# A change to a kernel

A Trainium2 kernel in Tile for eight cores. Each change is traced through the code before it is run; then its result is given, and at the end why.

## The inputs

From the reference program:

~~~python
D_MODEL = 1024
BATCH = 1
SEQ = 1024
DEPTH = 2
CHUNK = 64
HEAD_DIM = 64
A_Q_HEADS = 6
A_KV_HEADS = 2
A_GROUP = A_Q_HEADS // A_KV_HEADS
WINDOW = 128
A_PREV_CHUNKS = WINDOW // CHUNK - 1
A_BAND = (A_PREV_CHUNKS + 1) * CHUNK
B_HEADS = 6
B_QK_DIM = 32
B_V_DIM = 2 * B_QK_DIM
Q_BLOCK = 128
POOL_WINDOWS = (2, 4, 8, 16)
C_GROUPS = len(POOL_WINDOWS)
C_GROUP_DIM = 64
A_WIDTH = A_Q_HEADS * HEAD_DIM
B_WIDTH = B_HEADS * B_V_DIM
C_WIDTH = C_GROUPS * C_GROUP_DIM
MIX_WIDTH = A_WIDTH + B_WIDTH + C_WIDTH
IN_SPLITS = (A_Q_HEADS * HEAD_DIM, A_KV_HEADS * HEAD_DIM, A_KV_HEADS * HEAD_DIM,
             B_HEADS * 2 * B_QK_DIM, B_HEADS * 2 * B_QK_DIM, B_WIDTH, C_WIDTH)
IN_WIDTH = sum(IN_SPLITS)
IN_OFFSETS = tuple(int(v) for v in np.cumsum(IN_SPLITS)[:-1])
N_REL_BUCKETS = 32
REL_MAX_DISTANCE = 128
N_ATTN_HEADS = A_Q_HEADS + B_HEADS
D_FF = 2816
CONV_WIDTH = 3
LN_EPS = 1e-5
SUBLN_EPS = 1e-5
NEG_INF = -1e30
ALPHA = (2 * DEPTH) ** 0.25
def setup_float32(seed: int = 0) -> dict:
    key = jax.random.key(0)
    ks = jax.random.split(key, 24)
    f32 = jnp.float32
    nrm = lambda k, shape, sc: jax.random.normal(k, shape, f32) * sc
    return {
        'x': nrm(ks[0], (BATCH, SEQ, D_MODEL), 1.0),
        'w_in': nrm(ks[1], (DEPTH, D_MODEL, IN_WIDTH), D_MODEL ** -0.5),
        'a_sink': nrm(ks[2], (DEPTH, A_Q_HEADS), 0.5),
        'lam_q1': nrm(ks[3], (DEPTH, B_QK_DIM), 0.1),
        'lam_k1': nrm(ks[4], (DEPTH, B_QK_DIM), 0.1),
        'lam_q2': nrm(ks[5], (DEPTH, B_QK_DIM), 0.1),
        'lam_k2': nrm(ks[6], (DEPTH, B_QK_DIM), 0.1),
        'b_subln_g': 1.0 + nrm(ks[7], (DEPTH, B_V_DIM), 0.02),
        'c_pool_w': nrm(ks[8], (DEPTH, C_GROUPS, C_GROUP_DIM, C_GROUP_DIM), C_GROUP_DIM ** -0.5),
        'c_scale': 1.0 + nrm(ks[9], (DEPTH, C_WIDTH), 0.1),
        'w_o': nrm(ks[10], (DEPTH, MIX_WIDTH, D_MODEL), BETA * MIX_WIDTH ** -0.5),
        'ln1_g': 1.0 + nrm(ks[11], (DEPTH, D_MODEL), 0.02),
        'ln1_b': nrm(ks[12], (DEPTH, D_MODEL), 0.02),
        'w_up': nrm(ks[13], (DEPTH, D_MODEL, 2 * D_FF), D_MODEL ** -0.5),
        'conv_w': nrm(ks[14], (DEPTH, CONV_WIDTH, 2 * D_FF), CONV_WIDTH ** -0.5),
        'conv_b': nrm(ks[15], (DEPTH, 2 * D_FF), 0.02),
        'w_down': nrm(ks[16], (DEPTH, D_FF, D_MODEL), BETA * D_FF ** -0.5),
        'ln2_g': 1.0 + nrm(ks[17], (DEPTH, D_MODEL), 0.02),
        'ln2_b': nrm(ks[18], (DEPTH, D_MODEL), 0.02),
        'rel_bias': nrm(ks[19], (N_REL_BUCKETS, N_ATTN_HEADS), 0.5),
    }
def setup_float32(seed=0):
    import zlib
    import numpy as np
    out = dict(_drawn_inputs(seed))
    spreads = {}
    factors = {'a_sink': 8.0,
     'lam_q1': 8.0,
     'lam_k1': 3.223,
     'lam_q2': 3.785,
     'lam_k2': 3.257,
     'b_subln_g': 8.0,
     'conv_b': 6.463}
    for name, (base, spread) in spreads.items():
        noise = np.random.default_rng([zlib.crc32(name.encode()), seed]).standard_normal(out[name].shape)
        drawn = base * np.exp(spread * noise) if base else spread * noise
        out[name] = jnp.asarray(drawn.astype(out[name].dtype))
    for name, factor in factors.items():
        out[name] = (out[name] * factor).astype(out[name].dtype)
    return out
def setup_inputs():
    return {k: jnp.asarray(v).astype(jnp.bfloat16) for k, v in setup_float32(0).items()}
~~~

## The kernel

This version passes the check below. Parts that the changes do not touch are left out, as marked.

~~~python
import math
from contextlib import ExitStack
import numpy as np
import concourse.bass as bass
from concourse import mybir
from concourse.kernels.custom_comms.operand import DstId, remote_transfer
from concourse.libnrt import PhysicalAddress, get_dma_mask_from_physical, logical_to_physical_core_id
BF = mybir.dt.bfloat16
F32 = mybir.dt.float32
AF = mybir.ActivationFunctionType
ALU = mybir.AluOpType
AX = mybir.AxisListType
# ... lines 13 to 17 left out
ALPHA = 4.0 ** 0.25
# ... lines 19 to 28 left out
def _consts():
    import ml_dtypes
    bf = ml_dtypes.bfloat16
    ident = np.eye(128, dtype=np.float32)
    anti = np.zeros((128, 128), np.float32)
# ... lines 34 to 46 left out
    flag = np.zeros((2, 128, 3), np.float32)
    flag[1, :, 0] = 1.0
    flag[0, :, 1] = 1.0
    flag[0, :, 2] = NEG
    return np.concatenate([ident, anti, oh, two], 1).astype(bf), flag, cnt.reshape(2, 128, 256)
def kernel(tc, ins, outs):
# ... lines 53 to 57 left out
    pid = nc.partition_id()
    prev = (pid + 7) % 8
    notfirst = (pid + 7) // 8
    with (
        tc.sbuf_pool(name="const", bufs=1) as cp,
        tc.sbuf_pool(name="w", bufs=1) as wp,
        tc.sbuf_pool(name="act", bufs=1) as ap,
        tc.sbuf_pool(name="work", bufs=2) as wk,
        tc.sbuf_pool(name="small", bufs=4) as sm,
        tc.psum_pool(name="ps", bufs=1) as pp,
        tc.tile_pool(name="dram", bufs=1, space=bass.MemoryType.DRAM) as dp,
        tc.manual_schedule(engines=ENG),
    ):
        def bank(b, nb=1, dt=F32):
            n = 512 * nb * (1 if dt == F32 else 2)
            return pp.tile([128, n], dt, name=f"b{b}", tag=f"b{b}_{nb}_{dt}", offset=2048 * b)
        class Coll:
            def __init__(self, outs_, sems):
                self.st, self.outs, self.got = ExitStack(), outs_, set()
                self.cc = self.st.enter_context(tc.collective(replica_groups=GROUP, shared_outs=outs_, sems=sems))
            def send(self, i, src, **kw):
                self.cc.remote_dma_broadcast_einops(self.outs[i], src, remote_sem=self.cc.sems[i], **kw)
            def acquire(self, i):
                self.got.add(i)
                self.cc.wait_inc(self.cc.sems[i], 16, acquire=[self.outs[i]])
            def close(self):
                for i in range(len(self.outs)):
                    if i not in self.got:
# ... lines 86 to 94 stand in the diff
        ids = cp.tile([128, 704], BF, name="ids")
        nc.scalar.dma_start(out=ids[:], in_=d_id[:, :])
        oh = ids[0:32, 256:640]
# ... lines 98 to 104 stand in the diff
            src = ins["w_in"][l].rearrange("(k p) n -> p k n", p=128)
# ... lines 106 to 115 stand in the diff
        warmj = cp.tile([128, 512], BF, name="junk")
        nc.vector.memset(warmj[:].bitcast(F32), 0.0)
        sq_.dma_start(out=rb15[:], in_=ins["rel_bias"][15:16, :].to_broadcast([128, 12]))
# ... lines 119 to 125 stand in the diff
        wbd = cp.tile([128, 2, 2, 128], BF, name="wbd")
        nc.vector.memset(wbd[:].rearrange("p a b c -> p (a b c)").bitcast(F32), 0.0)
# ... lines 128 to 133 stand in the diff
            for i in range(2):
                nc.sync.dma_start(out=wbd[64 * i:64 * i + 64, :, :, 64 * i:64 * i + 64].rearrange("p l t d -> p (l t) d"),
                              in_=ins["c_pool_w"][:, :, :, :].rearrange("l (t g) c d -> g c (l t) d", g=2)[i])
            nc.sync.dma_start(out=rows[64:68, :], in_=ins["c_scale"][:, :].rearrange("l (k p) -> (l k) p", p=128))
            nc.sync.dma_start(out=rows[68:70, 0:64], in_=ins["b_subln_g"][:, :])
            nc.sync.dma_start(out=rows[68:70, 64:128], in_=ins["b_subln_g"][:, :])
            for i, n in enumerate(("ln1_g", "ln1_b", "ln2_g", "ln2_b")):
                nc.sync.dma_start(out=rows[16 * i:16 * i + 16, :], in_=ins[n][:, :].rearrange("l (k p) -> (l k) p", p=128))
        gB = cp.tile([128, 1024], BF, name="gB")
        bB = cp.tile([128, 1024], BF, name="bB")
        def load_late():
            for gu in range(2):
                off = pid * 352 + 2816 * gu
                nc.sync.dma_start(out=cvr[0:6, 352 * gu:352 * gu + 352],
                                  in_=ins["conv_w"][:, :, :].rearrange("l i n -> (l i) n")[:, bass.ds(off, 352)])
                nc.sync.dma_start(out=cvr[6:8, 352 * gu:352 * gu + 352], in_=ins["conv_b"][:, bass.ds(off, 352)])
            nc.sync.dma_start(out=gB[:], in_=ins["ln2_g"][1:2, :].to_broadcast([128, 1024]))
            nc.sync.dma_start(out=bB[:], in_=ins["ln2_b"][1:2, :].to_broadcast([128, 1024]))
        def gate(dst, after):
            nc.gpsimd.tensor_copy(dst, after)
        def load_wo(l, after):
            wo = wp.tile([128, 8, 1024], BF, name="w_o", tag="w_o")
            gate(wo[:, 0, 0:1], after)
            nc.sync.dma_start(out=wo[:], in_=ins["w_o"][l].rearrange("(k p) n -> p k n", p=128))
            return wo
        def load_wu(l):
            wu = wp.tile([128, 8, 704], BF, name="w_up", tag="w_up")
            src = ins["w_up"][l].rearrange("(k p) n -> p k n", p=128)
# ... lines 162 to 165 left out
        def load_wd(l, after):
            wd = wp.tile([128, 3, 1024], BF, name="w_dn", tag="w_dn")
            gate(wd[:, 0, 0:1], after)
            nc.sync.dma_start(out=wd[:, 0:2, :], in_=ins["w_down"][l, 0:256, :].rearrange("(k p) n -> p k n", p=128))
            nc.sync.dma_start(out=wd[0:96, 2, :], in_=ins["w_down"][l, 256:352, :])
            return wd
        w_o, w_u, w_d = {}, {}, {}
# ... lines 173 to 179 left out
        qbp = cp.tile([128, 6, 2, 2, 64], BF, name="qbp")
        nc.vector.memset(qbp[:].rearrange("p a b c d -> p (a b c d)").bitcast(F32), 0.0)
        akx = cp.tile([128, 2, 2, 384], BF, name="akx")
        nc.vector.memset(akx[:].rearrange("p a b c -> p (a b c)").bitcast(F32), 0.0)
# ... lines 184 to 186 left out
        def warm(n, b=7):
            p = bank(b)
            for _ in range(n):
                nc.tensor.matmul(p[:], junk[:, 0:128], junk[:], start=True, stop=True)
        def table(f):
            nc.scalar.activation(tiny[:, 1:2], tiny[:, 0:1], f)
        def transpose_in(src, evac, b0):
            for j in range(4):
                p = bank(b0[j], 1, BF)
                for k in (2 * j, 2 * j + 1):
                    nc.tensor.transpose(p[:, (k - 2 * j) * 128:(k - 2 * j + 1) * 128], src[k // 4][:, k % 4 * 128:(k % 4 + 1) * 128], ident)
# ... lines 198 to 221 stand in the diff
        tmpl = ap.tile([128, 2048], BF, name="tmpl", tag="xb")
        neg2 = float(np.array([NEG, NEG], dtype=c_id.dtype).view(np.float32)[0])
        nc.gpsimd.memset(tmpl[:, 0:1024].bitcast(F32), 0.0)
        nc.gpsimd.memset(tmpl[:, 1024:1472].bitcast(F32), neg2)
        rbf = cp.tile([128, 6], F32, name="rbf")
        nc.vector.tensor_copy(rbf[:], rb15[:, 6:12])
# ... lines 228 to 247 stand in the diff
            p = bank(7, 1, BF)
            nc.tensor.transpose(p[:, 0:70], rows[:, :], ident[0:70, 0:70])
            nc.vector.tensor_copy(vec[:], p[:, 0:70])
            nc.vector.tensor_scalar_mul(vec[:, 64:68], vec[:, 64:68], 1.0 / ALPHA)
            for l in range(2):
                nc.vector.tensor_scalar_mul(vec[:, 68 + l:69 + l], vec[:, 68 + l:69 + l],
                                            8.0 * (1.0 - lam_init[l]) / ALPHA)
        cv = cp.tile([128, 2, 3, 8], F32, name="cv")
        def conv_params():
            p = bank(6, 1, BF)
            for gu in range(2):
                for t, (o, n) in enumerate(FT):
                    i = gu * 3 + t
                    nc.tensor.transpose(p[0:n, i * 8:i * 8 + 8], cvr[:, 352 * gu + o:352 * gu + o + n], ident[0:8, 0:8])
            pv = p[:, 0:48].rearrange("p (g t c) -> p g t c", g=2, t=3)
            nc.vector.tensor_copy(cv[:, :, 0:2, :], pv[:, :, 0:2, :])
            nc.vector.tensor_copy(cv[0:96, :, 2, :], pv[0:96, :, 2, :])
# ... lines 265 to 267 left out
        def lam_params():
            for i in range(2):
                nc.vector.tensor_tensor(out=lt[:, i], in0=lams[:, 2 * i], in1=lams[:, 2 * i + 1], op=ALU.mult)
            nc.vector.tensor_reduce(out=ls[:], in_=lt[:], axis=AX.X, op=ALU.add)
# ... lines 272 to 283 left out
        def layer_norm(z):
# ... lines 285 to 288 left out
            nc.vector.scalar_tensor_tensor(out=rs[:, 1:2], in0=mv[:, 0:1], scalar=-1.0, in1=rs[:, 0:1],
                                           op0=ALU.mult, op1=ALU.mult)
            return mv, rs
        def normed(z, rs, dt):
            n = [wk.tile([128, 512], dt, name=f"nrm{h}", tag=f"nrm{h}", bufs=1) for h in range(2)]
            for i, (t, c0, w_) in enumerate(z):
                dst = n[c0 // 512][:, c0 % 512:c0 % 512 + w_]
                if i == 0:
                    nc.scalar.activation(dst, t[:, 0:w_], AF.Identity, bias=rs[:, 1:2], scale=rs[:, 0:1])
                else:
                    nc.vector.tensor_scalar(dst, t[:, 0:w_], rs[:, 0:1], rs[:, 1:2], op0=ALU.mult, op1=ALU.add)
            return n
        def ln_T(z, gcol, bcol, warmup, bs):
            mv, rs = layer_norm(z)
            warm(warmup)
            n = normed(z, rs, BF)
            xt = ap.tile([128, 8, 128], BF, name="xT", tag="xT", bufs=2)
            def ev(p, j):
                for k in (2 * j, 2 * j + 1):
                    src = p[:, (k - 2 * j) * 128:(k - 2 * j + 1) * 128]
                    g, b = vec[:, gcol + k:gcol + k + 1], vec[:, bcol + k:bcol + k + 1]
                    if j % 2:
                        nc.vector.tensor_scalar(xt[:, k, :], src, g, b, op0=ALU.mult, op1=ALU.add)
                    else:
                        nc.scalar.activation(xt[:, k, :], src, AF.Identity, bias=b, scale=g)
            transpose_in(n, ev, bs)
            return xt
        def residual(z, xt):
            for t, c0, w_ in z:
                for k in range(c0 // 128, (c0 + w_) // 128):
                    nc.tensor.matmul(t[:, k * 128 - c0:k * 128 - c0 + 128], xt[:, k, :], ident, start=(k * 128 == c0), stop=False,
# ... lines 320 to 403 stand in the diff
            s8 = wk.tile([128, 2, 80], F32, name="s8")
            s16 = wk.tile([128, 2, 80], F32, name="s16")
            mean = wk.tile([128, 2, 2, 64], F32, name="mean")
            yc = wk.tile([128, 2, 128], BF, name="yc")
            mi = misc[:, 0:256].rearrange("p (t s k) -> p t s k", t=2, s=2)
            eng = nc.gpsimd
            def ts(a):
# ... lines 411 to 420 stand in the diff
                    eng.tensor_add(s8[:, :, 7:80], s4[:, 1, :, 7:80], s4[:, 1, :, 3:76])
                elif part == 2:
                    eng.tensor_add(s16[:, :, 15:80], s8[:, :, 15:80], s8[:, :, 7:72])
                    eng.tensor_mul(mean[0:64, 0], s2[0:64, 0, :, 16:80], mi[0:64, 0])
                    eng.tensor_mul(mean[64:128, 0], s4[64:128, 0, :, 16:80], mi[64:128, 0])
                elif part == 3:
# ... lines 427 to 446 stand in the diff
                    nc.tensor.matmul(o, ident, biasA[:, h, 0:129], start=True, stop=False, skip_group_check=True)
# ... lines 448 to 464 stand in the diff
            sB = sm.tile([128, 12], F32, name="sB")
            rB = sm.tile([128, 12], F32, name="rB")
            ss = sm.tile([128, 6], F32, name="ss")
            S, E, W, D = {}, {}, {}, {}
            def qk(i):
                h, lo = i // 2, i % 2
                S[i] = bank(3) if lo else bank(0, 2)
                for hf in range(2 - lo):
                    c0 = h // 2 * 128 + 64 * hf
                    nc.tensor.matmul(S[i][:, hf * 512:(hf + 1) * 512], qbp[:, h, 1 - lo].rearrange("p m q -> p (m q)"),
                                     kvall[:, 0, :, c0:c0 + 64], start=True, stop=True)
            def score(i):
                n = 512 if i % 2 else 1024
                sb_ = wk.tile([128, 1024], F32, name="sb_", tag="hc", bufs=3)
                nc.vector.tensor_tensor_reduce(out=sb_[:, 0:n], in0=S[i][:], in1=biasB[:, i // 2, 1024 - n:1024], scale=-1.0, scalar=3.0e38,
                                               op0=ALU.add, op1=ALU.min, accum_out=nmB[:, i:i + 1])
                S[i] = sb_
            def expo(i):
                n = 512 if i % 2 else 1024
                E[i] = wk.tile([128, 1024], BF, name=f"e{i % 2}", tag=f"ho{i % 2}")
                o, e = E[i][:, 0:n], S[i][:, 0:n]
# ... lines 486 to 488 left out
            def recip(h):
                nc.vector.reciprocal(rB[:, 2 * h:2 * h + 2], sB[:, 2 * h:2 * h + 2])
            def diag(h, e):
                D[h] = wk.tile([128, 2, 64], BF, name="dg")
                e.tensor_tensor(out=D[h][:], in0=twl[:, l, :].unsqueeze(1).to_broadcast([128, 2, 64]),
# ... lines 494 to 506 left out
            def pv_mm(h):
                for r in range(8):
                    nc.tensor.matmul(OB(h), wsb[h % 2][:, r, :], kvall[:, 1, r, h * 64:h * 64 + 64], start=(r == 0), stop=(r == 7),
                                     skip_group_check=True)
            oBs = wk.tile([128, 384], BF, name="oBs")
            jk = wk.tile([128, 64], F32, name="jk")
# ... lines 513 to 520 left out
            def rms_b(j):
                if j == 2:
                    nc.scalar.mul(oBs[:, 320:384], OB(5), ss[:, 5:6])
                    nc.vector.tensor_scalar_mul(oBs[:, 256:320], OB(4), ss[:, 4:5])
                    return
                nc.vector.tensor_tensor(out=oBs[:, 128 * j:128 * j + 128].rearrange("p (h d) -> p h d", h=2),
                                        in0=oB[:, 128 * j:128 * j + 128].rearrange("p (h d) -> p h d", h=2),
                                        in1=ss[:, 2 * j:2 * j + 2].unsqueeze(2).to_broadcast([128, 2, 64]), op=ALU.mult)
            def rms_c(j):
                p = bank(7, 1, BF)
                nc.tensor.transpose(p[:, 0:128], oBs[:, j * 128:(j + 1) * 128], ident)
                nc.scalar.activation(mixT[:, 3 + j, :], p[:, 0:128], AF.Copy, scale=vec[:, 68 + l:69 + l])
            def proj_o(ks):
                for h in range(2):
                    for k in ks:
                        nc.tensor.matmul(z[h][0][:], mixT[:, k, :], w_o[l][:, k, h * 512:(h + 1) * 512],
# ... lines 537 to 579 stand in the diff
                    nc.tensor.matmul(p[:, t * 128:(t + 1) * 128], wbd[:, l, t, :], yc[:, t, :], start=True, stop=True)
                return p
            def c_ev(p):
                for t in range(2):
                    nc.scalar.activation(mixT[:, 6 + t, :], p[:, t * 128:(t + 1) * 128], AF.Copy,
                                         scale=vec[:, 64 + 2 * l + t:65 + 2 * l + t])
            oB = bank(6)
            for h in range(1, 6):
# ... lines 588 to 592 left out
                    qk(2 * h + 2)
                if h >= 2:
                    evac1(h - 2)
                    evac0(h - 2)
                if h == 5:
# ... lines 598 to 608 stand in the diff
                if h == 3:
                    square(0)
# ... lines 611 to 650 stand in the diff
            rms_b(2)
            rms_c(1)
            proj_o((3,))
            rms_c(2)
            proj_o((4,))
            proj_o((5,))
            table(AF.Silu)
            x1T = ln_T(z, 8 * l, 16 + 8 * l, 10, (2, 3, 4, 5))
            for i in range(4):
                xcc.send(i, x1T[:, 2 * i:2 * i + 2, :].rearrange("p k s -> p (k s)"), repeat="R p f -> S p R f")
            xcc.close()
            if l == 0:
                conv_params()
            warm(9)
            if l == 0:
                w_o[1] = load_wo(1, xl[3][:, 0, 0:1])
            wu, wd = w_u[l], w_d[l]
# ... lines 668 to 670 left out
            rss = [rbuf[:, 8 * c0:8 * (c0 + cn)].rearrange("p (r f) -> p r f", r=8) for c0, cn in PIECES]
            ycc = Coll(rss, len(PIECES))
            tiles = [(t, gu) for t in range(3) for gu in range(2)]
            hb = {tg: (6, 0, 2, 4, 6, 0)[i] for i, tg in enumerate(tiles)}
            def up_mm(hp, t, gu, ks, hfs=(0, 1)):
                o, n = FT[t]
                for hf in hfs:
                    dst = hp[hf][0:n, :] if t == 2 else hp[0:n, hf * 512:(hf + 1) * 512]
# ... lines 679 to 764 left out
            for pi, (c0, cn) in enumerate(PIECES):
# ... lines 766 to 768 left out
                for r0_ in range(0, 8, per):
# ... lines 770 to 777 left out
                    for q0, y in ys:
                        if pi == 0 and q0 < 3 * per:
                            down_mm(q0, y, per, c0, cn, (2,))
                        dst = snd[:, q0:q0 + per, :].rearrange("p r f -> p (r f)")
# ... lines 782 to 800 left out
            if l == 0:
                kvs = open_kv()
                xT = ln_T(z, 32 + 8 * l, 48 + 8 * l, 10, (5, 6, 0, 1))
            else:
# ... lines 805 to 829 left out
                for arm in tc.SwitchCoreId([mybir.EngineType.Pool]):
                    r, dst = arm.logical % 8, phys(arm, 0)
                    pa = PhysicalAddress.from_phys(dst)
                    for q in range(NP):
                        fcc.cc.remote_dma_fused([remote_transfer(
                            dst_ids=[DstId(rid=pa.rid, pnc=pa.pnc)],
                            dma_engine_mask=get_dma_mask_from_physical(arm.pa.phys, dst),
                            remote_sem=fcc.cc.sems[q].sem, src=yo[:, 1024 // NP * q:1024 // NP * (q + 1)],
                            dst=yall[:, q, r, :])])
                    if r == 0:
                        n_inc = sum(bin(get_dma_mask_from_physical(phys(arm, q), dst)).count("1") for q in range(8))
                        for q in range(NP):
                            fcc.cc.wait_inc(fcc.cc.sems[q], n_inc, acquire=[yall[:, q]])
# ... lines 843 to 849 left out
~~~

## The check

Each version is built for the chip and then run in the instruction-level simulator with its race detector on. The run must end, and the outputs must be finite and agree with the reference within bounds. A version can fail by a data race, a semaphore race, a deadlock, NaN or inf, wrong values, a read of memory that it has not written, or a refusal by the build. The simulator fills memory that was never written with NaN and refuses most reads of bytes that still belong to an earlier tile. Tile gives a tile its slot at its first write; tiles of one tag take their slots in the order in which the code first writes them, while other ready work may be reordered; a deadlock over slots is found when the kernel is built. The race detector takes semaphore waits and drains, with what follows from them, as order. Queue order serves between TensorE's matmuls and transposes, except in the row-tile case below; on another engine it does not order a compute instruction's write after an earlier compute instruction's read, whatever the distance. It also counts as data races, when nothing orders them, two engines on one PSUM bank and 32-partition quadrant, reads included; two matmuls from different row tiles of one tiling mode into one bank and quadrant; and two Pool instructions in which different Q7 cores both read or both write the same 16 partitions, the cores being counted from each operand's start partition. A wait on an engine's compute instruction covers its earlier compute instructions. Most reads of SBUF or PSUM bytes last written under another tensor's name are refused, padding included.

## Change 1, to the kernel above

~~~diff
--- before.py
+++ after.py
@@ -86,9 +86,10 @@
                         self.acquire(i)
                 self.st.close()
         def open_kv():
-            halall = ap.tile([128, 8, 320], BF, name="halall")
+            halall = ap.tile([128, 8, 256], BF, name="halall")
+            halc = ap.tile([128, 8, 64], BF, name="halc")
             kvall = ap.tile([128, 2, 8, 384], BF, name="kvall", tag="xa")
-            return halall, kvall, Coll([halall[:], kvall[:, 0], kvall[:, 1]], 3)
+            return halall, halc, kvall, Coll([kvall[:, 0], kvall[:, 1], halc[:], halall[:]], 4)
         kvs = open_kv()
         rb = cp.tile([32, 12], BF, name="rb")
         nc.scalar.dma_start(out=rb[:], in_=ins["rel_bias"][:, :])
@@ -98,7 +99,7 @@
         two = ids[:, 640:704]
         ident, anti = ids[:, 0:128], ids[0:64, 128:256]
         x_sb = ap.tile([128, 1024], BF, name="x_sb", tag="mixT")
-        WG = ((384, 640), (1792, 2048), (1024, 1408), (1408, 1792), (0, 384), (640, 1024))
+        WG = ((1024, 1408), (640, 1024), (1408, 1792), (1792, 2048), (384, 640), (0, 384))
         def load_win(l, groups=WG, w=None):
             if w is None:
                 w = wp.tile([128, 8, 2048], BF, name="w_in", tag="w_in")
@@ -106,10 +107,9 @@
             for a, b in groups:
                 nc.sync.dma_start(out=w[:, :, a:b], in_=src[:, :, a:b])
             return w
-        w_in = {0: load_win(0, WG[:1])}
         for s in range(2):
             nc.sync.dma_start(out=x_sb[64 * s:64 * s + 64], in_=ins["x"][0, bass.ds(pid * 64 + 512 * s, 64), :])
-        load_win(0, WG[1:3], w_in[0])
+        w_in = {0: load_win(0, WG[:3])}
         flag = cp.tile([128, 3], F32, name="flag")
         sq_ = nc.gpsimd
         rb15 = cp.tile([128, 12], BF, name="rb15")
@@ -119,7 +119,6 @@
         nc.gpsimd.dma_start(out=flag[:], in_=d_flag[bass.ds(notfirst, 1), :, :].rearrange("o p f -> p (o f)"))
         misc = cp.tile([128, 256], F32, name="misc")
         sink = cp.tile([128, 2, 6], BF, name="sink")
-        nc.sync.dma_start(out=sink[:], in_=ins["a_sink"][:, :].unsqueeze(0).to_broadcast([128, 2, 6]))
         lams = cp.tile([128, 4, 2, 32], BF, name="lams")
         rows = cp.tile([70, 128], BF, name="rows")
         cvr = cp.tile([8, 704], BF, name="cvr")
@@ -128,6 +127,7 @@
         def load_lams():
             nc.gpsimd.dma_start(out=misc[:], in_=d_misc[bass.ds(notfirst, 1), :, :].rearrange("o p f -> p (o f)"))
         def load_lam():
+            nc.sync.dma_start(out=sink[:], in_=ins["a_sink"][:, :].unsqueeze(0).to_broadcast([128, 2, 6]))
             for i, n in enumerate(("lam_q1", "lam_k1", "lam_q2", "lam_k2")):
                 nc.sync.dma_start(out=lams[:, i], in_=ins[n][:, :].unsqueeze(0).to_broadcast([128, 2, 32]))
         def load_rows():
@@ -198,24 +198,23 @@
                 evac(p, j)
         table(AF.Exp)
         warm(5)
-        xT = ap.tile([128, 8, 128], BF, name="xT", tag="xT", bufs=2)
-        def ev0(p, j):
-            dst = xT[:, 2 * j:2 * j + 2, :].rearrange("p k s -> p (k s)")
-            (nc.scalar.copy if j % 2 else nc.vector.tensor_copy)(dst, p[:, 0:256])
-        transpose_in((x_sb[:, 0:512], x_sb[:, 512:1024]), ev0, (0, 1, 2, 3))
         p = bank(6)
         nc.tensor.matmul(p[0:12, 0:384], rb[:], oh, start=True, stop=True)
         lsb = cp.tile([12, 384], BF, name="lsb")
         nc.vector.tensor_copy(lsb[:], p[0:12, 0:384])
         ldr = dp.tile([12, 384], BF, name="ldr")
         nc.sync.dma_start(out=ldr[:], in_=lsb[:])
-        load_win(0, WG[3:4], w_in[0])
         near = ap.tile([64, 12, 192], BF, name="near", tag="actT")
         lap = ldr[:]
         def load_near(h0):
             nc.sync.dma_start(out=near[:, h0:h0 + 6], in_=bass.AP(lap.tensor, lap.offset + 64 + h0 * 384, [[1, 64], [384, 6], [1, 192]]))
-        load_near(0)
         load_near(6)
+        load_lam()
+        xT = ap.tile([128, 8, 128], BF, name="xT", tag="xT", bufs=2)
+        def ev0(p, j):
+            dst = xT[:, 2 * j:2 * j + 2, :].rearrange("p k s -> p (k s)")
+            (nc.scalar.copy if j % 2 else nc.vector.tensor_copy)(dst, p[:, 0:256])
+        transpose_in((x_sb[:, 0:512], x_sb[:, 512:1024]), ev0, (0, 1, 2, 3))
         warm(4)
         biasA = cp.tile([128, 6, 132], BF, name="biasA")
         biasB = cp.tile([128, 6, 1024], BF, name="biasB")
@@ -228,20 +227,22 @@
         def bias_far():
             for h in range(6):
                 nc.vector.tensor_scalar_add(biasB[:, h, :], tmpl[:, bass.ds((7 - pid) * 64, 1024)], rbf[:, h:h + 1])
-        def near_mm(g, h):
-            p = bank((4, 5, 7)[g])
-            nc.tensor.matmul(p[:, 0:384], anti, near[:, h:h + 2, :], start=True, stop=True)
-            return p[:, 0:384].rearrange("p (a b) -> p a b", a=2)
-        def bias_a():
-            for g in range(3):
-                p, hh = near_mm(g, 2 * g), slice(2 * g, 2 * g + 2)
-                nc.vector.tensor_copy(biasA[64:128, hh, 0:128], p[64:128, :, 64:192])
-                nc.vector.tensor_copy(biasA[0:64, hh, 0:64], p[0:64, :, 128:192])
-                nc.vector.tensor_scalar_add(biasA[0:64, hh, 64:128], p[0:64, :, 64:128], flag[0:64, 2:3])
+        def bias_a_mm(g):
+            n = 4 - 2 * g
+            p = bank(7)
+            nc.tensor.matmul(p[:, 0:128 * n], anti, near[:, 4 * g:4 * g + n, 64:192], start=True, stop=True)
+            return p[:, 0:128 * n].rearrange("p (a b) -> p a b", a=n)
+        def bias_a_ev(g, p):
+            hh = slice(4 * g, 6 if g else 4)
+            nc.vector.tensor_copy(biasA[64:128, hh, 0:128], p[64:128])
+            nc.scalar.copy(biasA[0:64, hh, 0:64], p[0:64, :, 64:128])
+            nc.vector.tensor_scalar_add(biasA[0:64, hh, 64:128], p[0:64, :, 0:64], flag[0:64, 2:3])
         def bias_b():
             for g in range(3):
-                p = near_mm(g, 6 + 2 * g)
-                nc.vector.tensor_copy(biasB[:, 2 * g:2 * g + 2, bass.ds(pid * 64 + 384, 192)], p)
+                p = bank((4, 5, 7)[g])
+                nc.tensor.matmul(p[:, 0:384], anti, near[:, 6 + 2 * g:8 + 2 * g, :], start=True, stop=True)
+                nc.vector.tensor_copy(biasB[:, 2 * g:2 * g + 2, bass.ds(pid * 64 + 384, 192)],
+                                      p[:, 0:384].rearrange("p (a b) -> p a b", a=2))
         vec = cp.tile([128, 70], F32, name="vec")
         lam_init = [0.8 - 0.6 * math.exp(-0.3 * l) for l in range(2)]
         def vec_params():
@@ -320,84 +321,105 @@
                                      skip_group_check=True)
         for l in range(2):
             w = w_in[l]
-            HK, HV, HC = 0, 128, 256
-            KT, VB = 0, 384
-            hal = ap.tile([128, 320], BF, name="hal")
-            kv = ap.tile([128, 768], BF, name="kv")
+            hal = ap.tile([128, 256], BF, name="hal")
+            hcs_ = ap.tile([128, 64], BF, name="halcs")
+            kv = ap.tile([128, 2, 384], BF, name="kv")
+            cx = wk.tile([128, 2, 2, 80], F32, name="cx")
+            vpx = ap.tile([128, 2, 128], BF, name="vpx")
+            qa = ap.tile([128, 3, 128], BF, name="qa")
+            halall, halc, kvall, cc = kvs
+            P = {}
             def projT(dst, cols):
                 for k in range(8):
                     nc.tensor.matmul(dst, cols(k), xT[:, k, :], start=(k == 0), stop=(k == 7))
             def projR(dst, a, b):
                 for k in range(8):
                     nc.tensor.matmul(dst, xT[:, k, :], w[:, k, a:b], start=(k == 0), stop=(k == 7))
-            p = bank(6)
-            projT(p[:, 0:128], lambda k: w[:, k, 384:512])
-            projR(p[:, 128:256], 512, 640)
-            nc.vector.tensor_copy(hal[:, HK:HK + 256], p[:, 0:256])
-            cx = wk.tile([128, 2, 2, 80], F32, name="cx")
-            p = bank(7)
-            for j in range(2):
-                projT(p[:, j * 128:(j + 1) * 128], lambda k: w[:, k, 1792 + 128 * j:1920 + 128 * j])
-            pv = p[:, 0:256].rearrange("p (t s k) -> p t s k", t=2, s=2)
-            nc.vector.tensor_copy(hal[:, HC:HC + 64].rearrange("p (s t k) -> p t s k", s=2, t=2), pv[:, :, :, 48:64])
-            nc.scalar.copy(cx[:, :, :, 16:80], pv)
-            halall, kvall, cc = kvs
-            cc.send(0, hal[:], repeat="R p f -> S p R f")
+            def proj3(p, c0):
+                for j in range(3):
+                    projT(p[:, j * 128:(j + 1) * 128], lambda k: w[:, k, c0 + 128 * j:c0 + 128 + 128 * j])
+            def v_proj():
+                p = bank(2)
+                projR(p[:, 0:384], 1408, 1792)
+                nc.scalar.copy(kv[:, 1], p[:, 0:384])
+                cc.send(1, kv[:, 1], repeat="R p f -> S p R f")
+            def kva_mm(b=7):
+                p = P["kva"] = bank(b)
+                projT(p[:, 0:128], lambda k: w[:, k, 384:512])
+                projR(p[:, 128:256], 512, 640)
+            def kva_ev():
+                nc.vector.tensor_copy(hal[:], P["kva"][:, 0:256])
+                cc.send(3, hal[:], repeat="R p f -> S p R f")
+                for g in range(2):
+                    for e in range(2):
+                        nc.gpsimd.tensor_copy(akx[64 * e:64 * e + 64, g, e, :].rearrange("p (s k) -> p s k", s=2)[:, :, 0:64],
+                                              hal[64 * g:64 * g + 64, 0:128].rearrange("p (s k) -> p s k", s=2))
+                nc.gpsimd.tensor_copy(vpx[0:64, 0, :], hal[0:64, 128:256])
+                nc.gpsimd.tensor_copy(vpx[64:128, 1, :], hal[64:128, 128:256])
+            def c_mm_(b=7):
+                p = P["c"] = bank(b)
+                for j in range(2):
+                    projT(p[:, j * 128:(j + 1) * 128], lambda k: w[:, k, 1792 + 128 * j:1920 + 128 * j])
+            def c_ev_():
+                pv = P["c"][:, 0:256].rearrange("p (t s k) -> p t s k", t=2, s=2)
+                nc.vector.tensor_copy(hcs_[:].rearrange("p (s t k) -> p t s k", s=2, t=2), pv[:, :, :, 48:64])
+                nc.scalar.copy(cx[:, :, :, 16:80], pv)
+                cc.send(2, hcs_[:], repeat="R p f -> S p R f")
+            def qa_mm():
+                p = P["qa"] = bank(7)
+                proj3(p, 0)
+            def qa_ev():
+                nc.vector.tensor_scalar_mul(qa[:].rearrange("p a b -> p (a b)"), P["qa"][:, 0:384], 0.125)
+            hflat = halall[:].rearrange("p r f -> p (r f)")
+            hcflat = halc[:].rearrange("p r f -> p (r f)")
+            def halo():
+                cc.acquire(3)
+                cc.close()
+                for g in range(2):
+                    for e in range(2):
+                        src = hflat[64 * g:64 * g + 64]
+                        nc.gpsimd.tensor_copy(akx[64 * e:64 * e + 64, g, e, 64:128], src[:, bass.ds(prev * 256, 64)])
+                        nc.gpsimd.tensor_copy(akx[64 * e:64 * e + 64, g, e, 128:192], src[:, bass.ds(prev * 256 + notfirst * 64, 64)])
+                hv = bass.ds(prev * 256 + 128, 128)
+                nc.gpsimd.tensor_copy(vpx[64:128, 0, :], hflat[0:64, hv])
+                nc.gpsimd.tensor_scalar_mul(vpx[0:64, 1, :], hflat[64:128, hv], flag[64:128, 0:1])
+                nc.vector.scalar_tensor_tensor(out=vpx[0:64, 1, :], in0=hflat[0:64, hv], scalar=flag[0:64, 1:2],
+                                               in1=vpx[0:64, 1, :], op0=ALU.mult, op1=ALU.add)
+                nc.gpsimd.tensor_copy(biasA[:, :, 128], sink[:, l, :])
+            p = bank(2)
+            proj3(p, 1024)
+            nc.scalar.copy(kv[:, 0], p[:, 0:384])
+            cc.send(0, kv[:, 0], repeat="R p f -> S p R f")
             if l == 0:
-                gate(w[:, 0, 0:1], hal[:, 0:1])
-                gate(w[:, 0, 640:641], hal[:, 0:1])
-                load_win(0, WG[4:], w)
-                load_lam()
+                gate(w[:, 0, 1792:1793], kv[:, 0, 0:1])
+                load_win(0, WG[3:4], w)
                 bias_far()
-            for g in range(2):
-                for e in range(2):
-                    nc.gpsimd.tensor_copy(akx[64 * e:64 * e + 64, g, e, :].rearrange("p (s k) -> p s k", s=2)[:, :, 0:64],
-                                          hal[64 * g:64 * g + 64, HK:HK + 128].rearrange("p (s k) -> p s k", s=2))
-            vpx = ap.tile([128, 2, 128], BF, name="vpx")
-            nc.gpsimd.tensor_copy(vpx[0:64, 0, :], hal[0:64, HV:HV + 128])
-            nc.gpsimd.tensor_copy(vpx[64:128, 1, :], hal[64:128, HV:HV + 128])
-            if l == 0:
-                warm(9, 3)
-            p = bank(0)
-            for j in range(3):
-                projT(p[:, j * 128:(j + 1) * 128], lambda k: w[:, k, 1024 + 128 * j:1152 + 128 * j])
-            nc.vector.tensor_copy(kv[:, KT:KT + 384], p[:, 0:384])
-            cc.send(1, kv[:, KT:KT + 384], repeat="R p f -> S p R f")
-            def v_proj():
-                p = bank(1 + l)
-                projR(p[:, 0:384], 1408, 1792)
-                nc.scalar.copy(kv[:, VB:VB + 384], p[:, 0:384])
-                cc.send(2, kv[:, VB:VB + 384], repeat="R p f -> S p R f")
-                cc.close()
-            if l == 0:
-                v_proj()
-                load_lams()
-                bias_a()
-                bias_b()
-            else:
-                cc.acquire(0)
-                cc.acquire(1)
-            hflat = halall[:].rearrange("p r f -> p (r f)")
-            hk = ap.tile([128, 128], BF, name="hk")
-            nc.vector.tensor_copy(hk[:, 0:64], hflat[:, bass.ds(prev * 320, 64)])
-            nc.vector.tensor_copy(hk[:, 64:128], hflat[:, bass.ds(prev * 320 + notfirst * 64, 64)])
-            for g in range(2):
-                for e in range(2):
-                    nc.vector.tensor_copy(akx[64 * e:64 * e + 64, g, e, 64:192], hk[64 * g:64 * g + 64, :])
-            hv = bass.ds(prev * 320 + HV, 128)
-            nc.vector.tensor_copy(vpx[64:128, 0, :], hflat[0:64, hv])
-            nc.vector.tensor_scalar_mul(vpx[0:64, 1, :], hflat[64:128, hv], flag[64:128, 0:1])
-            nc.vector.scalar_tensor_tensor(out=vpx[0:64, 1, :], in0=hflat[0:64, hv], scalar=flag[0:64, 1:2],
-                                           in1=vpx[0:64, 1, :], op0=ALU.mult, op1=ALU.add)
-            nc.vector.tensor_copy(biasA[:, :, 128], sink[:, l, :])
             wsb = [wk.tile([128, 8, 128], BF, name="ws", tag="sg") for _ in range(2)]
             for t in wsb:
                 nc.gpsimd.memset(t[64:128, :, 0:64], 0.0)
-            qa = ap.tile([128, 3, 128], BF, name="qa")
-            p = bank(2)
-            for j in range(3):
-                projT(p[:, j * 128:(j + 1) * 128], lambda k: w[:, k, 128 * j:128 * j + 128])
-            nc.scalar.mul(qa[:].rearrange("p a b -> p (a b)"), p[:, 0:384], 0.125)
+            p = bank(3)
+            proj3(p, 640)
+            for b in range(4):
+                o = qbp[32 * b:32 * b + 32].rearrange("p (j h) s m q -> p j h s m q", h=2)[:, :, b // 2, :, b % 2, :]
+                i_ = p[32 * b:32 * b + 32, 0:384].rearrange("p (j s q) -> p j s q", j=3, s=2)
+                if b % 2:
+                    nc.vector.tensor_scalar_mul(o, i_, 32.0 ** -0.5)
+                else:
+                    nc.scalar.mul(o, i_, 32.0 ** -0.5)
+            if l == 0:
+                bias_b()
+                v_proj()
+                gate(w[:, 0, 384:385], kv[:, 1, 0:1])
+                load_win(0, WG[4:5], w)
+                load_near(0)
+                load_win(0, WG[5:], w)
+                load_lams()
+            else:
+                kva_mm(6)
+                c_mm_(7)
+                kva_ev()
+                c_ev_()
+            cc.acquire(0)
             mixT = ap.tile([128, 8, 128], BF, name="mixT", tag="mixT")
             s2 = wk.tile([128, 2, 2, 80], F32, name="s2")
             s4 = wk.tile([128, 2, 2, 80], F32, name="s4")
@@ -411,10 +433,11 @@
                 return a[:].rearrange("p t s k -> p (t s) k")
             def pool_c(part):
                 if part == 0:
-                    eng.tensor_scalar_mul(cx[:, :, 0, 0:16], hflat[:, bass.ds(prev * 320 + HC, 32)].rearrange("p (t k) -> p t k", t=2),
+                    cc.acquire(2)
+                    eng.tensor_scalar_mul(cx[:, :, 0, 0:16], hcflat[:, bass.ds(prev * 64, 32)].rearrange("p (t k) -> p t k", t=2),
                                           flag[:, 0:1])
                     eng.tensor_copy(cx[:, :, 1, 0:16],
-                                    hflat[:, bass.ds(prev * 320 + notfirst * 32 + HC, 32)].rearrange("p (t k) -> p t k", t=2))
+                                    hcflat[:, bass.ds(prev * 64 + notfirst * 32, 32)].rearrange("p (t k) -> p t k", t=2))
                     eng.tensor_add(ts(s2)[:, :, 1:80], ts(cx)[:, :, 1:80], ts(cx)[:, :, 0:79])
                 elif part == 1:
                     eng.tensor_add(ts(s4)[:, :, 3:80], ts(s2)[:, :, 3:80], ts(s2)[:, :, 1:78])
@@ -427,20 +450,11 @@
                     eng.tensor_mul(mean[0:64, 1], s8[0:64, :, 16:80], mi[0:64, 1])
                     eng.tensor_mul(mean[64:128, 1], s16[64:128, :, 16:80], mi[64:128, 1])
                     eng.tensor_sub(yc[:].rearrange("p t (s k) -> p (t s) k", s=2), ts(mean), ts(cx)[:, :, 16:80])
-            p = bank(3)
-            for j in range(3):
-                projT(p[:, j * 128:(j + 1) * 128], lambda k: w[:, k, 640 + 128 * j:768 + 128 * j])
-            qn = ap.tile([128, 3, 128], BF, name="qn")
-            nc.vector.tensor_scalar_mul(qn[:].rearrange("p a b -> p (a b)"), p[:, 0:384], 32.0 ** -0.5)
-            for b in range(4):
-                e = nc.vector if b < 2 else nc.gpsimd
-                e.tensor_copy(qbp[32 * b:32 * b + 32].rearrange("p (j h) s m q -> p j h s m q", h=2)[:, :, b // 2, :, b % 2, :],
-                              qn[32 * b:32 * b + 32].rearrange("p j (s q) -> p j s q", s=2))
             nmA = sm.tile([128, 6], F32, name="nmA")
             sA = sm.tile([128, 6], F32, name="sA")
             pA = ap.tile([128, 6, 132], BF, name="pA")
-            for g in range(2):
-                s = bank(4 + g)
+            def log_mm(g):
+                s = P["log"] = bank(7)
                 for j in range(3):
                     h = 3 * g + j
                     o = s[:, j * 132:j * 132 + 129]
@@ -448,17 +462,18 @@
                     for u in range(2):
                         nc.tensor.matmul(o[64 * u:64 * u + 64, 0:128], qa[:, h // 2, 64 * u:64 * u + 64],
                                          akx[:, g, h % 2, 128 * u:128 * u + 128], start=False, stop=True, skip_group_check=True)
-                sv = s[:, 0:396].rearrange("p (j m) -> p j m", j=3)[:, :, 0:129]
+            def log_ev(g):
+                sv = P["log"][:, 0:396].rearrange("p (j m) -> p j m", j=3)[:, :, 0:129]
                 nc.vector.tensor_reduce(out=nmA[:, 3 * g:3 * g + 3], in_=sv, axis=AX.X, op=ALU.max, negate=True)
                 for j in range(3):
                     h = 3 * g + j
                     nc.scalar.activation(pA[:, h, 0:129], sv[:, j, :], AF.Exp, bias=nmA[:, h:h + 1],
                                          accum_out=sA[:, h:h + 1])
-            if l == 0:
+            def loads():
                 load_rows()
-                w_o[0] = load_wo(0, kvall[:, 1, 0, 0:1])
+                w_o[0] = load_wo(0, hal[:, 0:1])
                 w_u[0] = load_wu(0)
-                w_d[0] = load_wd(0, kvall[:, 1, 0, 0:1])
+                w_d[0] = load_wd(0, hal[:, 0:1])
                 load_late()
                 w_in[1] = load_win(1)
             nmB = sm.tile([128, 12], F32, name="nmB")
@@ -537,43 +552,66 @@
                                          start=False, stop=(k == 5), skip_group_check=True)
             rA = sm.tile([128, 6], F32, name="rA")
             oAs = wk.tile([128, 384], BF, name="oAs")
-            pts = bank(6, 1, BF)
             ptS = wk.tile([128, 768], BF, name="ptS", bufs=1)
             def a_tr():
+                pts = P["pts"] = bank(7, 1, BF)
                 for h in range(6):
                     nc.tensor.transpose(pts[:, h * 128:(h + 1) * 128], pA[:, h, 0:128], ident)
+            def a_tr_ev():
+                nc.vector.tensor_copy(ptS[:], P["pts"][:, 0:768])
+                nc.vector.reciprocal(rA[:], sA[:])
             def a_pv():
+                oA = P["oA"] = bank(7)
                 for h in range(6):
                     for u in range(2):
                         nc.tensor.matmul(oA[64 * u:64 * u + 64, h * 64:h * 64 + 64], ptS[:, h * 128 + 64 * u:h * 128 + 64 * u + 64],
                                          vpx[:, u, h // 3 * 64:h // 3 * 64 + 64], start=True, stop=True, skip_group_check=True)
+            def a_pv_ev():
+                nc.vector.tensor_tensor(out=oAs[:].rearrange("p (h d) -> p h d", h=6),
+                                        in0=P["oA"][:, 0:384].rearrange("p (h d) -> p h d", h=6),
+                                        in1=rA[:].unsqueeze(2).to_broadcast([128, 6, 64]), op=ALU.mult)
+            def a_oT():
+                p = P["oT"] = bank(7, 1, BF)
+                for j in range(3):
+                    nc.tensor.transpose(p[:, j * 128:(j + 1) * 128], oAs[:, j * 128:(j + 1) * 128], ident)
+            def a_oT_ev():
+                nc.scalar.mul(mixT[:, 0:3, :].rearrange("p a b -> p (a b)"), P["oT"][:, 0:384], 1.0 / ALPHA)
+            def F(f, *a):
+                return lambda: f(*a)
+            def bam(g):
+                P["ba"] = bias_a_mm(g)
+            def bae(g):
+                bias_a_ev(g, P["ba"])
+            if l == 0:
+                sched = {
+                    (1, 1): [c_mm_], (2, 0): [c_ev_],
+                    (3, 0): [kva_mm], (3, 1): [kva_ev, loads, F(pool_c, 0), F(bam, 0)],
+                    (4, 0): [F(bae, 0), F(bam, 1)], (4, 1): [F(bae, 1), F(pool_c, 1), qa_mm],
+                    (5, 0): [qa_ev, halo, F(pool_c, 2), F(log_mm, 0)], (5, 1): [F(log_ev, 0), F(log_mm, 1)],
+                }
+                tail = [[F(log_ev, 1), F(pool_c, 3)], [a_tr, a_tr_ev], [a_pv, a_pv_ev], [a_oT, a_oT_ev]]
+            else:
+                sched = {
+                    (1, 0): [qa_mm], (1, 1): [qa_ev, halo, F(pool_c, 0), F(log_mm, 0)],
+                    (2, 0): [F(log_ev, 0), F(log_mm, 1)], (2, 1): [F(log_ev, 1), F(pool_c, 1)],
+                    (3, 0): [a_tr, a_tr_ev], (3, 1): [a_pv, F(pool_c, 2)], (4, 0): [a_pv_ev, a_oT], (4, 1): [a_oT_ev, F(pool_c, 3)],
+                }
+                tail = [[], [], [], []]
+            def slot(h, u):
+                for f in sched.get((h, u), [F(warm, 1)] if h < 5 else []):
+                    f()
             qk(0)
             qk(1)
-            a_tr()
+            if l == 1:
+                v_proj()
             score(0)
             expo(0)
             score(1)
             expo(1)
-            nc.vector.tensor_copy(ptS[:], pts[:, 0:768])
-            oA = bank(7)
             if l == 0:
                 lam_params()
             qk(2)
-            a_pv()
-            if l == 1:
-                v_proj()
-            else:
-                warm(2, 2)
-            nc.vector.reciprocal(rA[:], sA[:])
-            nc.vector.tensor_tensor(out=oAs[:].rearrange("p (h d) -> p h d", h=6),
-                                    in0=oA[:, 0:384].rearrange("p (h d) -> p h d", h=6),
-                                    in1=rA[:].unsqueeze(2).to_broadcast([128, 6, 64]), op=ALU.mult)
-            pool_c(0)
             qk(3)
-            p = bank(2, 1, BF)
-            for j in range(3):
-                nc.tensor.transpose(p[:, j * 128:(j + 1) * 128], oAs[:, j * 128:(j + 1) * 128], ident)
-            nc.scalar.mul(mixT[:, 0:3, :].rearrange("p a b -> p (a b)"), p[:, 0:384], 1.0 / ALPHA)
             def c_mm():
                 p = bank(7)
                 for t in range(2):
@@ -598,11 +636,12 @@
                     z = [(bank(0), 0, 512), (bank(1), 512, 512)]
                     residual(z, xT)
                 combine(h - 1)
-                if h < 5:
-                    warm(1)
+                slot(h, 0)
+                if h == 2:
+                    cc.acquire(1)
                 if h >= 2:
                     pv_mm(h - 2)
-                if h == 5:
+                if h == 5 and l == 1:
                     proj_o((0, 1))
                 score(2 * h + 1)
                 expo(2 * h + 1)
@@ -611,40 +650,50 @@
                     square(1)
                     if l == 0:
                         vec_params()
-                if h == 2:
-                    xlb = ap.tile([128, 4, 8, 256], BF, name="xlb", tag="xb")
-                    xl = [xlb[:, i] for i in range(4)]
-                    xcc = Coll(xl, 4)
                 if h < 5:
                     qk(2 * h + 3)
-                    warm(1)
-                if h < 4:
-                    pool_c(h)
+                slot(h, 1)
                 if h == 3 and l == 1:
                     w_d[1] = load_wd(1, kvall[:, 1, 0, 0:1])
                 if h == 4:
                     rms_a(0)
+            xlb = ap.tile([128, 4, 8, 256], BF, name="xlb", tag="xb")
+            xl = [xlb[:, i] for i in range(4)]
+            xcc = Coll(xl, 4)
+            def tl(i):
+                for f in tail[i]:
+                    f()
             evac1(4)
             recip(5)
+            tl(0)
             diag(5, nc.vector)
             evac0(4)
             square(2)
             square(3)
             rms_a(1)
-            cps = c_mm()
+            if l == 1:
+                cps = c_mm()
             combine(5)
-            c_ev(cps)
+            tl(1)
+            if l == 1:
+                c_ev(cps)
             evac1(5)
             evac0(5)
             oB4 = bank(5)
             pv_mm(4)
             rms_b(0)
-            proj_o((2,))
+            tl(2)
+            if l == 1:
+                proj_o((2,))
             square(4)
             oB5 = bank(4)
             pv_mm(5)
             square(5)
             rms_a(2)
+            tl(3)
+            if l == 0:
+                proj_o((0, 1, 2))
+                c_ev(c_mm())
             rms_c(0)
             proj_o((6, 7))
             rms_b(1)
~~~

### Trace

1. Hunks in order.
 - `open_kv`: `halall` becomes [128,8,256], new `halc` [128,8,64]; collective outputs are K, V, `halc`, `halall`, with four semaphores.
 - `WG` and the load order change. `sink` moves into `load_lam`.
 - The bias table work precedes the x transposes. `load_near(0)` moves to later.
 - `bias_a` splits into `bias_a_mm`/`bias_a_ev` on bank 7.
 - The layer head becomes functions: `v_proj` on bank 2; `kva_mm`, `c_mm_`, `qa_mm` default to bank 7; `halo` runs mostly on Pool.
 - `pool_c(0)` gains `cc.acquire(2)`. `qn` is gone. `log_mm`/`log_ev` use bank 7.
 - Loads of rows and later weights go into `loads()`.
 - The A branch uses bank 7 throughout and `sched`/`tail` place it. `slot(h, 0)`, `slot(h, 1)` and `cc.acquire(1)` at h==2 enter the loop. `xcc` opens after the loop.

2. Sizes. `halall` plus `halc` is 8·256·2 + 8·64·2 = 5120 bytes per partition, the old 8·320·2. `hal` plus `halcs` is 512+128 = 640, as before. `kv` stays 1536. `qn` and `hk` go away. Space closes.

3. Halo indices. `hal` is 256 wide, K at 0:128 and V at 128:256; the reads `prev * 256`, `prev * 256 + notfirst * 64` and `prev * 256 + 128` match. `halcs` puts s outermost in blocks of 32, so `prev * 64 + notfirst * 32` picks the right half. These indices close.

4. Weight columns in layer 0. `load_win(0, WG[:3])` brings 1024:1408, 640:1024 and 1408:1792, read by K, Q and V. Columns 1792:2048 are issued before `c_mm_`, 384:640 before `kva_mm`, 0:384 before `qa_mm`. Every column group has its writer before its reader.

5. Engine operands. `qbp` is written from PSUM bank 3 by ScalarE for b=0,2 and VectorE for b=1,3, each on its own 32-partition quadrant; the PSUM page of the Trainium skill says different quadrants of a bank do not collide. All new Pool operands (`akx`, `vpx`, `hflat`, `biasA`, `sink` among them) are SBUF, so Pool never touches PSUM. `bias_a_ev` lets both engines read quadrants 0 and 1 of bank 7; Tile serializes same-bank pairs. That closes.

6. Slots of layer 0 on bank 7. (1,1) `c_mm_`, then (2,0) `c_ev_`: between them lies the head of trip h=2, with no printed user of bank 7. (3,0) `kva_mm` does `p = P["kva"] = bank(7)`; its reader `kva_ev` stands in (3,1). Does anything take bank 7 between?

7. Trip h=3 of layer 0, in order: `slot(3, 0)` with `kva_mm`; `pv_mm(1)`; `score(7)`; `expo(7)`; then `if h == 3:` `square(0)`, `square(1)`, `if l == 0: vec_params()`; then `qk(9)`; then `slot(3, 1)` with `kva_ev`, `loads`, `pool_c(0)`, `bam(0)`. The hunk's line numbers join `square(0)` at 610 directly to `square(1)` at 611, so `vec_params` does belong to this trip.

8. `vec_params` begins `p = bank(7, 1, BF)`, at `offset=2048 * b`: the same 2048 bytes as the F32 tile holding kva. Only the tag differs. The new tile's first write is `nc.tensor.transpose(p[:, 0:70], rows[:, :], ...)`. The kva tile is released only after all its accessors, the last being `nc.vector.tensor_copy(hal[:], P["kva"][:, 0:256])`. On VectorE that copy stands behind `nc.vector.tensor_copy(vec[:], p[:, 0:70])`, which needs the transpose. So the transpose waits for the kva release, the release for `kva_ev`, `kva_ev` for VectorE to pass the `vec` copy, and that copy for the transpose. Under `manual_schedule`, with the written order kept per engine, this is a cycle. If the differing tag let the write through, `kva_ev` would read bytes last written under another name.

9. The same trip has a second defect. `vec_params` reads `rows`, whose only printed writers are in `load_rows`, now called only from `loads()` in (3,1), after `vec_params`. The removed block `if l == 0: load_rows()` stood before the loop. So the transpose reads `rows` before its load in program order. Taken alone this is a read of unwritten memory.

10. Layer 1 waits. Before the loop `cc.acquire(0)` runs. (1,1) calls `halo`: `cc.acquire(3)`, then `cc.close()`. `got` is then {0,3}, so `close` acquires 1 and 2 and ends the context. V has been sent by `v_proj` after `qk(1)`, so these waits are met.

11. The next entry in (1,1) is `F(pool_c, 0)`, which calls `cc.acquire(2)` again; at h==2 `cc.acquire(1)` follows. `acquire` has no test of `got`: it adds i and calls `wait_inc(..., 16, ...)`. Each semaphore gets one send per layer, thus one increment of 16, already consumed. A second wait after closing has nothing to meet it. In layer 0 the order is 0, 1 (h=2), 2 (slot 3,1), 3 (slot 5,0), then `close` with nothing left, so only layer 1 shows this. How the builder treats a wait on a closed collective is not printed; a further 16 would be waited for in vain.

12. Remaining bank 7 handoffs. Layer 0: `bam(0)` to `bae(0)` crosses only the h=3 tail and the h=4 head; `qa_mm` (4,1) to `qa_ev` (5,0) and `log_mm(1)` to `log_ev(1)` have no printed bank 7 user between. Layer 1: `qa_mm` (1,0) to `qa_ev` (1,1) is clean, `vec_params` being limited to l==0; `a_pv` (3,1) to `a_pv_ev` (4,0) is clean. `warm` runs only in slots without an entry, such as (2,1) in layer 0, after `c_ev_`. In layer 1 `kva_mm(6)` is evacuated before `oB = bank(6)`.

13. Weighing. The slot cycle on bank 7 at h=3 of layer 0 follows from program order on every schedule and is the kind the build finds, before any simulated read. The early read of `rows` is equally certain; it would come first only if the build let the bank cycle pass or rejected the read while tracing. The repeated acquires in layer 1 point to a hang as well. The forecast is a deadlock, most likely found at build over bank 7, with an unwritten read as the alternative.

Verdict before the run: it deadlocks (chance of passing: 3 in 100).

### Result

The version deadlocked.

~~~text
concourse.bass_interp.DeadlockException: Deadlock detected!
Tile b7_533 (needed by I-534, InstMatmult from kernel.py::250) is waiting for a slot of tag 'b7_1_dt.bfloat16' of pool 'ps' (bufs=1); live tiles on the bytes of that tag's free slots: b7_502.
If tiles on the same bytes must be live at the same time, give one of them other bytes, for example with offset= or a larger ring window.
Core 0, ins I-535, InstTensorCopy from kernel.py::251 deadlocked waiting for instruction I-534, InstMatmult from kernel.py::250 to complete in instruction I-535
Core 0, ins I-536, InstTensorScalarPtr from kernel.py::252 deadlocked waiting for instruction I-535, InstTensorCopy from kernel.py::251 to complete in instruction I-536
Core 0, ins I-537, InstTensorScalarPtr from kernel.py::254 deadlocked waiting for instruction I-535, InstTensorCopy from kernel.py::251 to complete in instruction I-537
Core 0, ins I-537, InstTensorScalarPtr from kernel.py::254 deadlocked waiting for instruction I-536, InstTensorScalarPtr from kernel.py::252 to start in instruction I-537
Core 0, ins I-538, InstTensorScalarPtr from kernel.py::254 deadlocked waiting for instruction I-535, InstTensorCopy from kernel.py::251 to complete in instruction I-538
Core 0, ins I-538, InstTensorScalarPtr from kernel.py::254 deadlocked waiting for instruction I-537, InstTensorScalarPtr from kernel.py::254 to start in instruction I-538
Core 0, ins I-540, InstMatmult from kernel.py::489 deadlocked waiting for instruction I-534, InstMatmult from kernel.py::250 to start in instruction I-540
Core 0, ins I-541, InstTensorCopy from kernel.py::351 deadlocked waiting for instruction I-538, InstTensorScalarPtr from kernel.py::254 to start in instruction I-541
Core 0, ins I-542, InstRemoteDMABroadcastHostgenTriggerAnt from kernel.py::79 deadlocked waiting for instruction I-541, InstTensorCopy from kernel.py::351 to complete in instruction I-542
Core 0, ins I-543, InstTensorCopy from kernels/tile_ow
~~~

## Trying a fix

Step 8: b7_533 is the tile of vec_params, first written by I-534; live b7_502 is the kva tile, whose reader I-541 (line 351, kva_ev) stands behind that transpose. The bank handoff must close first. Steps 9 and 11 name the early rows read and the repeated acquires, mended too.

~~~diff
--- before.py
+++ after.py
@@ -79,4 +79,6 @@
                 self.cc.remote_dma_broadcast_einops(self.outs[i], src, remote_sem=self.cc.sems[i], **kw)
             def acquire(self, i):
+                if i in self.got:
+                    return
                 self.got.add(i)
                 self.cc.wait_inc(self.cc.sems[i], 16, acquire=[self.outs[i]])
@@ -587,5 +589,5 @@
                     (1, 1): [c_mm_], (2, 0): [c_ev_],
                     (3, 0): [kva_mm], (3, 1): [kva_ev, loads, F(pool_c, 0), F(bam, 0)],
-                    (4, 0): [F(bae, 0), F(bam, 1)], (4, 1): [F(bae, 1), F(pool_c, 1), qa_mm],
+                    (4, 0): [F(bae, 0), vec_params, F(bam, 1)], (4, 1): [F(bae, 1), F(pool_c, 1), qa_mm],
                     (5, 0): [qa_ev, halo, F(pool_c, 2), F(log_mm, 0)], (5, 1): [F(log_ev, 0), F(log_mm, 1)],
                 }
@@ -649,6 +651,4 @@
                     square(0)
                     square(1)
-                    if l == 0:
-                        vec_params()
                 if h < 5:
                     qk(2 * h + 3)
~~~

At (4, 0) bae(0) has read bank 7 and bam(1) has not written it, while loads() in (3, 1) has already issued the rows loads. No printed reader of vec comes earlier. The guard leaves one count of 16 per semaphore, so layer 1 announces nothing twice. No space is added. The remaining risk is a further fault hidden by the build stop, such as a Pool hazard in halo or load_win(1) standing before qa_mm. Chance of passing: 66 in 100.

The patched version passed the check.

The patched version passed the simulator's check; it was not run on a chip. The pass confirms that the bank 7 handoff at `(4, 0)` closes. It does not test the move and the guard separately, so the need for the guard is argued, not proven. The patch cures the fault and keeps the change: only `vec_params` comes later. The slot in `tail[0]` after `F(log_ev, 1)` would also serve by the printed lines.

## Why change 1 failed

The deciding rule comes from the message: a tile must wait while a live tile holds its bytes, whatever the tag. Before the change the same `vec_params` call was safe. Bank 7's `oA` was evacuated before the loop, and the `warm(1)` tiles that took the bank inside the loop have no reader to wait for.

On a chip. The build stops while the instructions are being ordered, so no program exists and nothing reaches a chip.

The trace in hindsight. The forecast of a deadlock was right, and step 8 decided it: the message shows the cycle it drew.

Step 11 is false at "already consumed": `wait_inc` only declares a count, so the second `acquire` announces a further 16 that no send supplies. Nor is the 16 one increment: each of the eight senders adds 2. If the builder accepts the call on a closed collective, a hang still follows, since announced counts are awaited at the end (not run).

Step 12 is false at "`warm` runs only in slots without an entry": `warm(5)`, `warm(4)` and `warm(9)` are also called.

Step 9's early read of `rows` and step 11's repeated acquire were real in the code but not reached. The patched version has neither: `vec_params` follows `loads`, and `acquire` returns if `i in self.got`. Step 11 left the builder's treatment of a closed collective open; the results do not settle it.

To carry over. When a change splits a PSUM write and its evacuation into separate slots of a loop, list every call between them, unchanged ones included, that takes the same bank under any tag. When it moves a load into such a slot, check that the load still precedes every reader.
